# A change to a kernel

A Trainium2 kernel in raw Bass. Each change is traced through the code before it is run; then its result is given, and at the end why.

## The inputs

From the reference program:

~~~python
D_MODEL = 2048
BATCH = 1
SEQ = 256
DEPTH = 1
N_MIXERS = 2
N_HEADS = 16
HEAD_DIM = 128
N_KV_GROUPS = 4
HEADS_PER_GROUP = N_HEADS // N_KV_GROUPS
CMP_BLOCK = 32
CMP_STRIDE = 16
CMP_HIDDEN = 2 * HEAD_DIM
SEL_BLOCK = 64
SEL_TOPK = 16
WINDOW = 512
Q_BLOCK = 128
N_GATES = 3
KV_WIDTH = N_KV_GROUPS * HEAD_DIM
NSA_IN_COLS = N_HEADS * HEAD_DIM + 6 * KV_WIDTH + N_GATES * N_HEADS
REL_BUCKETS = 32
REL_MAX_DIST = 128
SSM_GROUP = 16
SSM_GROUPS = D_MODEL // SSM_GROUP
SSM_STATE = 64
D_FF = ((8 * D_MODEL + 2) // 3 + 255) // 256 * 256
N_NSA_LAYERS = (DEPTH + N_MIXERS - 1) // N_MIXERS
N_S5_LAYERS = DEPTH // N_MIXERS
RMS_EPS = 1e-6
NEG_INF = -1e30
FORCE_SCORE = 1e9
CHUNK = 64
MLSTM_HEADS = 8
MLSTM_WIDTH = D_MODEL
MLSTM_HEAD_DIM = MLSTM_WIDTH // MLSTM_HEADS
QK_CONV_WIDTH = 4
POOL_GROUPS = 4
POOL_WIDTH = D_MODEL // 2
POOL_GROUP_DIM = POOL_WIDTH // POOL_GROUPS
POOL_WINDOWS = (2, 4, 8, 16)
_drawn_inputs = setup_inputs
def setup_inputs(seed=0):
    out = dict(first_inputs(seed))
    for name, value in second_inputs(seed + 1).items():
        if name != "x":
            out[name + "_2"] = value
    return out
def setup_inputs(seed=0):
    import zlib
    import numpy as np
    out = dict(_drawn_inputs(seed))
    spreads = {}
    factors = {'mix_norm_g': 3.259,
     'cmp_pos_k': 7.917,
     'mlstm_i_bias_2': 64.0,
     'qk_conv_b_2': 8.0,
     'mlstm_norm_w_2': 3.088,
     'ffn_norm_g': 4.253,
     'cmp_pos_v': 2.715}
    for name, (base, spread) in spreads.items():
        noise = np.random.default_rng([zlib.crc32(name.encode()), seed]).standard_normal(out[name].shape)
        drawn = base * np.exp(spread * noise) if base else spread * noise
        out[name] = jnp.asarray(drawn.astype(out[name].dtype))
    for name, factor in factors.items():
        out[name] = (out[name] * factor).astype(out[name].dtype)
    return out
~~~

## The kernel

This version passes the check below. Parts that the changes do not touch are left out, as marked.

~~~python
import math
from contextlib import ExitStack, contextmanager
import numpy as np
import concourse.bass as bass
from concourse import mybir
F32 = mybir.dt.float32
F32R = mybir.dt.float32r
ACT = mybir.ActivationFunctionType
ALU = mybir.AluOpType
P = 128
S = 256
D = 2048
TT = S // P
KT = D // P
# ... lines 15 to 19 left out
FF = 5632
FKT = FF // P
CH = 2 * DH
MH, MD = 8, 256
# ... lines 24 to 27 left out
BLK, FT = 512, 4
HB, HT = BLK // 2, FT // 2
CC = 1024
NB = KT // 2
ND = FKT // 2
RING = 4
AHEAD = 3
NUP = FF // BLK
# ... lines 36 to 41 left out
C_OUT = C_Q + 4 * NB
C_UP = C_OUT + 4 * NB
C_DOWN = C_UP + 2 * NUP * NB
C_ML = C_DOWN + 4 * ND
C_MG = C_ML + 1 + 4 * NML
C_WO = C_MG + 4 * NMG
CHUNKS = C_WO + 4 * NB
NARROW = (C_G1, C_ML + NB)
# ... lines 50 to 61 stand in the diff
TRI = P + S
KC = 16
K1 = KC + S
O_SEL, O_CMP, O_WIN = 0, TRI, TRI + 32
PCOLS = O_WIN + TRI
# ... lines 67 to 69 left out
MIX, FFN, FINAL, PRE = range(4)
WARM_UP = 14
ATT_SLOTS = 12
def real(gi, n):
    return n < HPG and (not isinstance(gi, int) or gi * HPG + n >= 0)
class Pos:
    def __init__(self, base, i=0, n=0):
        if isinstance(i, int):
            base, i, n = base + i * n, 0, 0
        assert n % RING == 0
        self.base, self.i, self.n = base, i, n
    def at(self, j):
        return self.base + j if self.n == 0 else self.i * self.n + (self.base + j)
    def slot(self, j):
        return (self.base + j) % RING
    def lap(self, j):
        lap = (self.base + j) // RING
        return lap if self.n == 0 else self.i * (self.n // RING) + lap
    def exists(self, j):
        return self.n != 0 or self.base + j < CHUNKS
    def after_first_lap(self, j):
        return self.n != 0 or self.base + j >= RING
class Chain:
    def __init__(self, engine, done):
        self.engine, self.done, self.start, self.k, self.i, self.per = engine, done, 0, 0, 0, 0
    def link(self, instruction):
        self.k += 1
        instruction.then_inc(self.done, 1)
        base = self.start + self.k
        self.engine.wait_ge(self.done, base if isinstance(self.i, int) else self.i * self.per + base)
    @contextmanager
    def loop(self, start, end, per):
        self.start, self.k = self.start + self.k, 0
        with self.engine.Fori(start, end) as i:
            self.i, self.per = i, per
            self.start -= start * per
            yield i
            assert self.k == per, (self.k, per)
        self.start, self.k, self.i, self.per = self.start + end * per, 0, 0, 0
def program(nc, d):
    ctx = ExitStack()
    def sb(name, shape, dt=F32, scope=ctx):
        return scope.enter_context(nc.sbuf_tensor(name, shape, dt))
    def sem(name):
        return ctx.enter_context(nc.semaphore(name))
    raw = [sb(f"raw{n}", [P, CC]) for n in range(RING)]
    w_hl = [sb(f"w_hl{n}", [P, 2, CC], F32R) for n in range(RING)]
# ... lines 117 to 120 left out
    gains = sb("gains", [P, 4, KT])
    gain2 = sb("gain2", [P, KT])
    stat = sb("stat", [P, 2, S])
    sq = sb("sq", [P, FT, S])
    cross = sb("cross", [P, HT, S])
    rms = sb("rms", [P, 4, S + TT])
# ... lines 127 to 158 left out
            bias_g = sb("bias_g", [P, HPG, S + TT * NC], scope=s1c)
            top = sb("top", [P, 3, TT], scope=s1c)
            ntop = sb("ntop", [P, 3, TT], scope=s1c)
            total = [sb(f"total{n}", [P, 3, TT], scope=s1c) for n in range(2)]
            share = [sb(f"share{n}", [P, 3, TT], scope=s1c) for n in range(2)]
# ... lines 164 to 171 stand in the diff
        yb_hl = sb("yb_hl", [P, 2 * len(POOLS), 2, S], F32R, scope=s3)
        with ExitStack() as s3a:
            cur = sb("cur", [P, CUR], scope=s3a)
            decay = sb("decay", [P, MH, TRI], scope=s3a)
            emm = sb("emm", [P, TT, MH], scope=s3a)
            head_gain = sb("head_gain", [P, KT], scope=s3a)
# ... lines 178 to 181 left out
            vm = sb("vm", [P, TT, BLK], scope=s3a)
# ... lines 183 to 214 left out
    sets = [ctx.enter_context(nc.psum_tensor(f"set{n}", [P, 2 * BLK], F32)) for n in range(2)]
# ... lines 216 to 219 left out
    hi_ready, lo_ready = sem("hi_ready"), sem("lo_ready")
    chunks_done = sem("chunks_done")
    taken = sem("taken")
# ... lines 223 to 230 left out
    var_ready, rms_ready = sem("var_ready"), sem("rms_ready")
    rel_done, u_ready, u_out, bias_in = sem("rel_done"), sem("u_ready"), sem("u_out"), sem("bias_in")
    gates_sig, gates_done, gates_ready = sem("gates_sig"), sem("gates_done"), sem("gates_ready")
    blk_in_ready, blk_h_ready, blk_ready = sem("blk_in_ready"), sem("blk_h_ready"), sem("blk_ready")
    hid_ready, hid_done, hid_copied, kvc_sum, kvc_ready = sem("hid_ready"), sem("hid_done"), sem("hid_copied"), sem("kvc_sum"), sem("kvc_ready")
    vg_ready, bg_in = sem("vg_ready"), sem("bg_in")
# ... lines 237 to 243 stand in the diff
    yb_made, ybh_ready, yb_ready = sem("yb_made"), sem("ybh_ready"), sem("yb_ready")
    conv_ready, conv_sig, qkv_ready = sem("conv_ready"), sem("conv_sig"), sem("qkv_ready")
    gt_done, g2_pre, g2_log, g2_f, f_done, g_ready, g_row_done, g_row_ready, g_bc_done, decay_arg, decay_ready = (
        sem("gt_done"), sem("g2_pre"), sem("g2_log"), sem("g2_f"), sem("f_done"), sem("g_ready"), sem("g_row_done"),
        sem("g_row_ready"), sem("g_bc_done"), sem("decay_arg"), sem("decay_ready"))
# ... lines 249 to 262 left out
    def sums(unit):
        both = sets[unit % 2][:, :].rearrange("p (f m s) -> p f m s", f=HT, m=2)
# ... lines 265 to 267 left out
    def rows(n, count=FT):
        return row(n).unsqueeze(1).to_broadcast([P, count, S])
    def col(n, t):
        return rms[:, n, S + t:S + t + 1]
    def flat(ap):
        return ap.rearrange("p a b -> p (a b)")
    def parts(at, j):
        w, whole = w_hl[at.slot(j)], raw[at.slot(j)][:, :]
        if at.n == 0 and at.at(j) in NARROW:
            both = w[:, :, :].rearrange("p a c -> p (a c)").rearrange("p (k a c) -> p k a c", k=KT, a=2)
            return both[:, :, 0, :], both[:, :, 1, :], whole.rearrange("p (k c) -> p k c", k=KT)
        return w[:, 0, :], w[:, 1, :], whole
# ... lines 280 to 285 stand in the diff
    def piece(tile, t, q):
        return tile[:, t, q * BLK:(q + 1) * BLK]
    def ml_block(i, b):
        if isinstance(i, int) and i == 0 and b == 0:
# ... lines 290 to 294 left out
    def _(sp):
        def load(c, slot):
            sp.dma_start(raw[slot][:, :], d["weights"][c]).then_inc(raw_ready[slot], 16)
# ... lines 298 to 306 left out
        for n in range(RING):
            sp.wait_ge(lo_ready, n + 1)
# ... lines 309 to 311 left out
        with sp.Fori(2, CHUNKS // RING) as i:
            for n in range(RING):
                sp.wait_ge(lo_ready, i * RING + (n - RING + 1))
                load(i * RING + n, n)
        for c in range(CHUNKS // RING * RING, CHUNKS):
            sp.wait_ge(lo_ready, c - RING + 1)
            load(c, c % RING)
        for t, q, ready, count in ((0, 0, y_ready, 1), (0, 1, y_ready, 2), (0, 2, y2_ready, 1), (0, 3, y2_ready, 2),
                                   (1, 0, y_ready, 3), (1, 1, y_ready, 4), (1, 2, y2_ready, 3), (1, 3, y_ready, 5)):
            sp.wait_ge(ready, count)
# ... lines 322 to 324 left out
    def _(pool):
        own = Chain(pool, pool_own)
# ... lines 327 to 333 left out
        pool.wait_ge(chunks_done, 2)
# ... lines 335 to 346 left out
        def load_bias(gi):
            pool.dma_start(bias_g[:, :, :], bias[:, bass.ds(gi * HPG, HPG), :]).then_inc(bg_in, 16)
        def group(gi, first=False, last_group=False):
# ... lines 350 to 369 left out
        group(0, first=True)
# ... lines 371 to 373 left out
        pool.wait_ge(chunks_done, C_ML)
# ... lines 375 to 379 left out
        with pool.Fori(1, 4) as i:
            pool.wait_ge(cur_free, i)
            g.tensor_copy(dec[:, :, :], decay[:, bass.ds(i * 2, 2), :]).then_inc(dec_ready, 1)
            pool.dma_start(cur[:, :], d["cur"][i]).then_inc(cur_in, 16)
        pool.wait_ge(chunks_done, C_WO)
        pool.dma_start(post_row[:, :], bass.AP(tensor=d["post"].tensor, offset=0, ap=[[0, P], [1, D]])).then_inc(post_in, 16)
# ... lines 386 to 389 left out
    def _(act):
        own = Chain(act, act_own)
        a = nc.scalar.activation
        def split(at, j):
            if not at.exists(j):
                return
            act.wait_ge(raw_ready[at.slot(j)], (at.lap(j) + 1) * 16)
            if at.after_first_lap(j):
                act.wait_ge(chunks_done, at.at(j) - (RING - 1))
            high, _, whole = parts(at, j)
            a(high, whole, ACT.Copy).then_inc(hi_ready, 1)
        def take_cross(done, unit, src, dst):
            act.wait_ge(chunks_done, done)
            if not isinstance(unit, int) or unit > 0:
                act.wait_ge(taken, unit)
            a(dst, src, ACT.Copy).then_inc(crossed, 1)
        def splits(at, count, extras=None, unit=None, the_set=0):
            for j in range(count):
                split(at, j + AHEAD)
                if unit is not None and j == count // 2:
                    take_cross(at.at(j), unit, sums(the_set)[1], cross[:, :, :])
                if extras and j in extras:
                    extras[j]()
            if unit is not None:
                take_cross(at.at(count), unit + 1, sums(the_set + 1)[1], cross[:, :, :])
        def operand(kt, n):
            gain = gain2[:, kt] if n is None else gains[:, n, kt]
            a(x_hl[:, kt, 0, :], h[:, kt, :], ACT.Copy, scale=gain).then_inc(xh_ready, 1)
        def root(n, count):
            act.wait_ge(var_ready, count)
            a(rms[:, n, :], rtmp[:, :], ACT.Sqrt).then_inc(rms_ready, 1)
        def square(dst, src, free, scale=1.0):
            if free is not None:
                act.wait_ge(stats_ready, free)
            return a(dst, src, ACT.Square, scale=scale)
        act.dma_start(gains[:, :, :], d["gains"]).then_inc(gains_in, 16)
# ... lines 426 to 437 left out
        a(w_hl[0][:, 0, 0:BLK], raw[0][:, 0:BLK], ACT.Copy).then_inc(hi_half, 1)
        operand(bass.ds(2, 1), MIX)
        operand(bass.ds(3, 1), MIX)
        a(w_hl[0][:, 0, BLK:], raw[0][:, BLK:], ACT.Copy).then_inc(hi_ready, 1)
# ... lines 442 to 444 left out
        def square_x(n):
            square(x_sq[n], h[:, 4 * n:4 * n + 4, :], None).then_inc(sq_ready, 1)
# ... lines 447 to 451 left out
        for n in range(2):
            def blk_high(n=n):
                act.wait_ge(blk_in_ready, 2 * n + 2)
                a(blk_hl[:, n, :, 0:GROUPS * NC], blk_in[:, :, :, :].rearrange("p l g c -> p l (g c)"),
                  ACT.Copy).then_inc(blk_h_ready, 1)
            splits(Pos(C_KV + 2 * NB, n, NB), NB, {2: blk_high}, B_KV + 4 + 2 * n)
        def gate_sigmoid():
            act.wait_ge(taken, B_G1 + 1)
            a(g_sig[:, :], g_sig[:, :], ACT.Sigmoid).then_inc(gates_sig, 1)
# ... lines 461 to 477 left out
        def take_pt(gi, n):
# ... lines 479 to 485 left out
            a(prob_t[:, 1, :], m[3][:, 0:TRI], ACT.Copy).then_inc(pt_ready, 1)
# ... lines 487 to 500 left out
        with act.Fori(1, GROUPS - 1) as gi:
            splits(Pos(C_Q + NB, gi, NB), NB, attentions(gi), gi * 2 + (B_Q + 2), B_Q)
        def out_operand(n):
            for f in range(FT):
                act.wait_ge(taken, n * 2 + B_OUT if n else B_OUT + 1)
                operand(bass.ds(n * FT + f, 1), FFN)
        def out_square(n):
            square(sq[:, :, :], h[:, bass.ds(n * FT, FT), :], n + 1).then_inc(sq_ready, 1)
        splits(Pos(C_OUT), 2 * NB, attentions(3, ATT_SLOTS + 1) | {15: lambda: out_operand(0)})
        splits(Pos(C_OUT + 2 * NB), NB, {0: lambda: out_square(0), 1: lambda: out_operand(1), 4: lambda: out_square(1)})
# ... lines 511 to 529 stand in the diff
                free = i * 4 + (5 + 2 * b)
# ... lines 531 to 537 stand in the diff
                last = a(dst[:, t, :], by_tokens(i, b)[:, t, :], ACT.Sigmoid, scale=col(PRE, t))
            last.then_inc(done, 1)
        def zg_sigmoid(i):
            at = ml_block(i, 5)[0]
            act.wait_ge(chunks_done, at.at(NB))
            token_sigmoid(i, 5, z_gate, zg_sig)
        def ya_high(i):
            act.wait_ge(yat_done, i + 1)
            for f in range(FT):
                kt = i * FT + f
                last = a(ya_hl[:, kt, 0, :], by_features[:, f, :], ACT.Copy, scale=head_gain[:, kt:kt + 1])
            last.then_inc(yah_ready, 1)
        def mlstm(i, first):
            splits(ml_block(i, 0)[0], NB, {6: lambda: root(FINAL, 3)} if first else
                   {0: lambda: zg_sigmoid(i - 1), 3: lambda: ya_high(i - 1)}, ml_block(i, 0)[1], ml_set(i, 0))
            if first:
                root(PRE, 4)
# ... lines 555 to 557 left out
            a(t2[:, 0:2, :], t1[:, 2:4, :], ACT.Sigmoid).then_inc(z_sig, 1)
# ... lines 559 to 565 left out
            def yb_high():
                act.wait_ge(yb_made, i + 1)
                a(yb_hl[:, bass.ds(i * 2, 2), 0, :], t2[:, 2:4, :], ACT.Copy).then_inc(ybh_ready, 1)
            def conv_sigmoid(n):
                act.wait_ge(conv_ready, i * 2 + (n + 1))
                a(t2[:, :, :], t1[:, :, :], ACT.Sigmoid).then_inc(conv_sig, 1)
# ... lines 572 to 585 left out
            def take_pmt(n):
                act.wait_ge(mpt_done, i * 2 + (n + 1))
                a(pm_t[:, :], m[1][:, 0:TRI], ACT.Copy).then_inc(mpt_ready, 1)
# ... lines 589 to 598 left out
            act.wait_ge(chunks_done, at.at(NB))
# ... lines 600 to 604 left out
        def merge_gate(at, b, dst, done):
            act.wait_ge(chunks_done, at.at(NB))
# ... lines 607 to 609 left out
        def merged_high(i):
            act.wait_ge(mgt_done, i + 1)
            a(m_hl[:, bass.ds(i * FT, FT), 0, :], by_features, ACT.Copy).then_inc(mh2_ready, 1)
# ... lines 613 to 631 left out
        def square_out(n, t):
            if n < 3:
                act.wait_ge(chunks_done, C_WO + (n + 1) * NB)
            elif t == 0:
                act.wait_ge(half_out, 1)
            else:
                act.wait_ge(chunks_done, CHUNKS)
# ... lines 639 to 642 left out
        def scale_out(t, q):
            a(piece(y_t, t, q), piece(y_t, t, q), ACT.Copy, scale=post[:, t:t + 1]).then_inc(y_scaled, 1)
# ... lines 645 to 665 left out
    def _(dve):
        own = Chain(dve, dve_own)
        v = nc.vector
        tt, stt = v.tensor_tensor, v.scalar_tensor_tensor
        def split(at, j):
# ... lines 671 to 673 left out
            high, low, whole = parts(at, j)
            tt(low, whole, high.bitcast(F32), ALU.subtract).then_inc(lo_ready, 1)
        def splits(at, count, extras=None, urgent=None, half=None):
            for j in range(count):
                if urgent and j in urgent:
                    urgent[j]()
                split(at, j + AHEAD)
                if half and j == count // 2:
                    dve.wait_ge(chunks_done, at.at(count // 2))
                    half()
                if extras and j in extras:
                    extras[j]()
            dve.wait_ge(chunks_done, at.at(count))
        def psum(number):
            return sets[number % 2][:, :].rearrange("p (f s) -> p f s", f=FT)
        def summed(dst, unit, the_set, no_cross):
            dve.wait_ge(crossed, unit + (1 - no_cross))
            return tt(dst, sums(the_set)[0], cross[:, :, :], ALU.add)
        def halves(dst):
            return [dst[:, h * HT:(h + 1) * HT, :] for h in range(2)]
# ... lines 694 to 698 left out
        def variance(count, bank=0, width=S + TT):
            dve.wait_ge(stats_sum, count)
            own.link(v.tensor_scalar(rtmp[:, 0:width], m[bank][:, 0:width], 1.0 / D, EPS, ALU.mult, ALU.add))
            v.reciprocal(rtmp[:, 0:width], rtmp[:, 0:width]).then_inc(var_ready, 1)
# ... lines 703 to 721 left out
        def add_squares(src, k, count, first):
            dve.wait_ge(sq_ready, count)
            own.link(tt(src[:, 0:2, :], src[:, 0:2, :], src[:, 2:4, :], ALU.add))
            if first:
                last = tt(stat[:, k, :], src[:, 0, :], src[:, 1, :], ALU.add)
            else:
                own.link(tt(src[:, 0, :], src[:, 0, :], src[:, 1, :], ALU.add))
                last = tt(stat[:, k, :], stat[:, k, :], src[:, 0, :], ALU.add)
            last.then_inc(stats_ready, 1)
        def take(unit, the_set, no_cross, dst, norm, scale=None):
# ... lines 732 to 736 left out
        def take_block(at, unit, the_set, no_cross, dst, norm, scale=None, free=None, **steps):
            low, high = halves(dst)
            def take_low():
                if free:
                    dve.wait_ge(*free)
                take(unit, the_set, no_cross, low, norm, scale)
            splits(at, NB, half=take_low, **steps)
            take(unit + 1, the_set + 1, no_cross, high, norm, scale)
# ... lines 745 to 775 left out
        for n in range(2):
# ... lines 777 to 785 left out
            def blk_low(n=n):
                dve.wait_ge(blk_h_ready, n + 1)
                tt(blk_hl[:, n, :, LOW:], blk_in[:, :, :, :].rearrange("p l g c -> p l (g c)"),
                   blk_hl[:, n, :, 0:GROUPS * NC].bitcast(F32), ALU.subtract).then_inc(blk_ready, 1)
            def take_keys(half, n=n):
# ... lines 791 to 796 left out
                tt(dst, dst, rows(MIX, HT).rearrange(split_in_two, t=TT), ALU.mult).then_inc(taken, 1)
# ... lines 798 to 831 left out
        def compressed():
# ... lines 833 to 837 left out
            for t in range(TT):
                low = slice(t * HALF_ROWS + 2 * PART, t * HALF_ROWS + 3 * PART)
# ... lines 840 to 868 left out
        def make_share(gi, n):
# ... lines 870 to 876 left out
            tt(share[n % 2][:, :, :], total[n % 2][:, :, :],
               gate[:, bass.ds(head, 1), :, :].rearrange("p a b t -> p (a b) t"), ALU.mult).then_inc(share_ready, 1)
        def make_parts(gi, n):
# ... lines 880 to 890 left out
            tt(part[1], pr_c, part[0].bitcast(F32), ALU.subtract).then_inc(parts_ready, 1)
        def take_head(gi, n):
            head = gi * HPG + n
            dve.wait_ge(o_done, head + 1)
            halves = "p (t s) -> p t s"
            src = m[1][:, 0:S].rearrange(halves, t=TT)[:, :, ::-1]
            high = o_hl[:, bass.ds(head, 1), 0, :].rearrange("p a (t s) -> p (a t) s", t=TT)
            low = o_hl[:, bass.ds(head, 1), 1, :].rearrange("p a (t s) -> p (a t) s", t=TT)
            own.link(v.tensor_copy(high, src))
            tt(low, src, high.bitcast(F32), ALU.subtract).then_inc(o_ready, 1)
# ... lines 901 to 913 left out
        take_block(Pos(C_Q + NB), B_Q + 2, B_Q, NO_CROSS_Q, q_t[:, :, ::-1], MIX, q_scale,
                   extras=heads_out(0), urgent=softmaxes(0))
        with own.loop(1, GROUPS - 1, 5 * HPG + 2) as gi:
            take_block(Pos(C_Q + NB, gi, NB), gi * 2 + (B_Q + 2), B_Q, NO_CROSS_Q, q_t[:, :, ::-1], MIX, q_scale,
                       extras=heads_out(gi), urgent=softmaxes(gi))
        def add_to_h(number, kts):
            own.link(tt(h[:, kts, :], sums(number)[0], h[:, kts, :], ALU.add))
            tt(h[:, kts, :], sums(number)[1], h[:, kts, :], ALU.add).then_inc(taken, 1)
        def out_operands(n, count):
            dve.wait_ge(taken, count)
            for f in range(FT):
                operand(bass.ds(n * FT + f, 1), FFN, n * FT + (KT + f + 1))
        def out_block(n):
            kts = bass.ds(n * FT, FT)
            tt(h[:, kts, :], psum(B_OUT + n), h[:, kts, :], ALU.add).then_inc(taken, 1)
        def first_out():
            dve.wait_ge(chunks_done, C_OUT + 14)
            out_block(0)
        def h_squares(n):
            return lambda: add_squares(sq, 0, n + 5, n == 0)
        splits(Pos(C_OUT), 2 * NB, heads_out(3, ATT_SLOTS + 1) | {14: first_out, 15: lambda: out_operands(0, B_OUT + 1)},
               softmaxes(3, ATT_SLOTS))
        for n, extras in ((2, {0: lambda: out_block(1), 1: lambda: out_operands(1, B_OUT + 2), 2: h_squares(0), 5: h_squares(1)}),
                          (3, {1: lambda: out_operands(2, B_OUT + 4), 5: h_squares(2)})):
            unit = B_OUT + 2 * n - 2
            splits(Pos(C_OUT + n * NB), NB, extras,
# ... lines 940 to 972 stand in the diff
            for f in range(FT):
                operand(bass.ds(j * FT + f, 1), None, 2 * KT + j * FT + f + 1)
        def second_variance():
            dve.wait_ge(rms_ready, 3)
            own.link(tt(rtmp[:, :], rms[:, FINAL, :], rms[:, FINAL, :], ALU.mult))
            own.link(tt(rtmp[:, :], rtmp[:, :], m[1][:, 0:S + TT], ALU.mult))
            own.link(v.tensor_scalar(rtmp[:, :], rtmp[:, :], 1.0 / D, EPS, ALU.mult, ALU.add))
            v.reciprocal(rtmp[:, :], rtmp[:, :]).then_inc(var_ready, 1)
        def z_silu_tokens(i):
            dve.wait_ge(zg_sig, i + 1)
            dve.wait_ge(o_sig, i + 1)
            for t in range(TT):
                last = stt(z_gate[:, t, :], by_tokens(i, 5)[:, t, :], col(PRE, t), z_gate[:, t, :], ALU.mult, ALU.mult)
# ... lines 986 to 997 left out
        def mlstm(i, first):
# ... lines 999 to 1001 left out
            if first:
                splits(at, NB, final_squares(3) | {6: lambda: variance(4), 7: second_variance}, half=lambda: summed(
                    t1[:, 0:2, :], number, the_set, NO_CROSS_ML).then_inc(taken, 1))
                summed(t1[:, 2:4, :], number + 1, the_set + 1, NO_CROSS_ML).then_inc(taken, 1)
                dve.wait_ge(taken, number + 2)
                dve.wait_ge(rms_ready, 4)
                own.link(tt(rms[:, PRE, :], rms[:, PRE, :], rms[:, FINAL, :], ALU.mult))
                tt(t1[:, :, :], t1[:, :, :], rows(PRE), ALU.mult).then_inc(first_normed, 1)
                splits(Pos(C_ML + NB), 1)
                dve.wait_ge(crossed, B_ML + 3 - NO_CROSS_ML)
                own.link(tt(g_fm[:, :], sets[(B_ML + 2) % 2][0:2 * MH, 0:S], cross[0:2 * MH, 0, :], ALU.add))
                tt(g_fm[:, :], sets[(B_ML + 2) % 2][0:2 * MH, S:2 * S], g_fm[:, :], ALU.add).then_inc(taken, 1)
                dve.wait_ge(taken, B_ML + 3)
                tt(g_fm[:, :], g_fm[:, :], rms[0:2 * MH, PRE, 0:S], ALU.mult).then_inc(gates_normed, 1)
            else:
                splits(at, NB, {0: lambda: z_silu_tokens(i - 1), 1: lambda: ya_product(i - 1), 4: lambda: ya_low(i - 1)},
                       half=lambda: take(number, the_set, no_cross, t1[:, 0:2, :], PRE))
# ... lines 1019 to 1022 left out
            def gate_inputs():
# ... lines 1024 to 1028 left out
                stt(g_t[:, 0, :, :], forget, -1.0, forget, ALU.mult, ALU.min).then_inc(g2_pre, 1)
            def log_forget():
                dve.wait_ge(g2_log, 1)
                stt(g_t[:, 0, :, :], g_pre[:, :, MH:2 * MH], 0.0, g_t[:, 1, :, :], ALU.min, ALU.subtract).then_inc(g2_f, 1)
            def cumulated():
# ... lines 1034 to 1036 left out
                tt(g_t[:, 2, :, :], g_pre[:, :, 0:MH], sums, ALU.subtract).then_inc(g_ready, 1)
# ... lines 1038 to 1061 left out
            def pooled():
# ... lines 1063 to 1066 left out
                stt(t2[:, 0:2, :], total, 1.0 / w, t1[:, 0:2, :], ALU.mult, ALU.subtract).then_inc(pool_ready, 1)
# ... lines 1068 to 1073 left out
            def yb_low():
                dve.wait_ge(ybh_ready, i + 1)
                kts = bass.ds(i * 2, 2)
                tt(yb_hl[:, kts, 1, :], t2[:, 2:4, :], yb_hl[:, kts, 0, :].bitcast(F32), ALU.subtract).then_inc(yb_ready, 1)
# ... lines 1078 to 1092 left out
            def silu(dst, b, scale):
                dve.wait_ge(conv_ready, i * 2 + (b + 1))
                dve.wait_ge(conv_sig, i * 2 + (b + 1))
                stt(dst, t1[:, :, :], scale, t2[:, :, :], ALU.mult, ALU.mult).then_inc(qkv_ready, 1)
            def together(*steps):
                return lambda: [step() for step in steps]
            if first:
                extras = {0: together(z_silu, lambda: twice(0)), 1: together(gate_inputs, pooled), 3: log_forget,
                          4: together(take_mixed, cumulated), 6: together(yb_low, row_copy)}
            else:
# ... lines 1103 to 1105 left out
                extras = {k: together(*steps) for k, steps in enumerate(doublings)} | {5: take_mixed, 7: yb_low}
# ... lines 1107 to 1110 left out
            if first:
                args = [lambda k=k: arguments(k) for k in range(MH // 2)]
                extras = taps | {4: args[0], 5: together(q_silu, args[1]), 6: args[2], 7: args[3]}
            else:
                extras = taps | {5: q_silu}
            take_block(*ml_block(i, 2), ml_set(i, 2), no_cross, cq[:, :, 3:S + 3], PRE, free=(conv_ready, i * 2 + 1),
                       extras=extras)
# ... lines 1118 to 1158 left out
        def merged_low(i):
            dve.wait_ge(mh2_ready, i + 1)
            kts = bass.ds(i * FT, FT)
            tt(m_hl[:, kts, 1, :], by_features, m_hl[:, kts, 0, :].bitcast(F32), ALU.subtract).then_inc(m_ready, 1)
# ... lines 1163 to 1196 left out
        def finish(t, q, rows):
            stt(piece(y_t, t, q), piece(y_t, t, q), post[:, t:t + 1], rows, ALU.mult, ALU.add).then_inc(y_ready, 1)
# ... lines 1199 to 1217 left out
        dve.wait_ge(chunks_done, CHUNKS)
# ... lines 1219 to 1226 left out
    def _(pe):
        mm = nc.tensor.matmul
        def await_set(number):
            if isinstance(number, int):
                if number > 1:
                    pe.wait_ge(taken, number - 1)
            else:
                pe.wait_ge(taken, number - 1)
        def block_features(at, j, out, hl, kts, first):
            pe.wait_ge(lo_ready, at.at(j) + 1)
# ... lines 1237 to 1246 left out
        def block_tokens(at, j, out, hl, kts, first):
            pe.wait_ge(lo_ready, at.at(j) + 1)
# ... lines 1249 to 1268 left out
        def unit_features(at, j, out, hl, kts, first, low_first):
            w = w_hl[at.slot(j)]
            tiles = [(k, kt, f) for k, kt in enumerate(kts) for f in range(HT)]
            def high():
                for k, kt, f in tiles:
                    c = slice(k * HB + f * P, k * HB + (f + 1) * P)
                    last = mm(out[:, f * 2 * S:(f + 1) * 2 * S], w[:, 0, c], hl[:, kt, :, :], start=first and k == 0, stop=low_first,
                              skip_group_check=True)
                return last
            def low():
                pe.wait_ge(lo_ready, at.at(j) + 1)
                for k, kt, f in tiles:
                    c = slice(k * HB + f * P, k * HB + (f + 1) * P)
                    last = mm(out[:, f * 2 * S + S:(f + 1) * 2 * S], w[:, 1, c], hl[:, kt, 0, :], start=False,
                              stop=not low_first, skip_group_check=True)
                return last
            if low_first:
                low()
# ... lines 1287 to 1311 stand in the diff
                pe.wait_ge(*wait)
            emit().then_inc(chunks_done, 1)
        def unit(at, j0, number, the_set, n, ready, hl, emit, steps, first_wait=None):
            if first_wait is not None:
                pe.wait_ge(*first_wait)
            else:
                await_set(number)
            for j in range(n):
                kts = range(4 * j, 4 * j + 4)
                chunk(at, j0 + j, ready(kts[-1]) if ready else None,
                      lambda: emit(at, j0 + j, sets[the_set % 2], hl, kts, j == 0, j % 2 == 1))
                if steps and j0 + j in steps:
                    steps[j0 + j]()
        def gemm_tokens(at, the_set, n=NB, ready=None, hl=x_hl, steps=None):
            for j in range(n):
                kts = (2 * j, 2 * j + 1)
                chunk(at, j, ready(kts[1]) if ready else None, lambda: block_tokens(at, j, sets[the_set % 2], hl, kts, j == 0))
                if steps and j in steps:
                    steps[j]()
        def gemm(at, number, the_set, n=NB, ready=None, hl=x_hl, emit=(unit_features, unit_features), steps=None,
                 first_wait=None):
            for half in range(2):
                unit(at, half * (n // 2), number + half, the_set + half, n // 2, ready if half == 0 else None, hl,
                     emit[half], steps, first_wait if half == 0 else None)
        def narrow(at, out):
            pe.wait_ge(lo_ready, at.at(0) + 1)
            w = w_hl[at.slot(0)][:, :, :].rearrange("p a c -> p (a c)")
            for kt in range(KT):
                last = mm(out[:, 0:2 * S], w[:, kt * 2 * LOW:(kt + 1) * 2 * LOW], x_hl[:, kt, :, :], start=kt == 0, stop=kt == KT - 1,
                          skip_group_check=True)
            last.then_inc(chunks_done, 1)
        def operand_ready(count):
            return lambda kt: (x_ready, count + kt + 1)
# ... lines 1345 to 1347 left out
        def relative():
            pe.wait_ge(rel_in, 32)
            pe.wait_ge(consts, 1)
            mm(m[3][0:HEADS, :], rel[:, :], ohd[:, :], start=True, stop=True).then_inc(rel_done, 1)
        def stats(k, bank, count):
            pe.wait_ge(stats_ready, count)
            mm(m[bank][:, 0:S], ones[:, :], stat[:, k, :], start=True, stop=True)
            for t in range(TT):
                last = mm(m[bank][:, S + t:S + t + 1], stat[:, k, t * P:(t + 1) * P], ones[:, 0:1], start=True, stop=True)
            last.then_inc(stats_sum, 1)
        def first_chunk(j):
            at, out = Pos(C_KV), sets[(B_KV + j % 2) % 2]
            w = w_hl[at.slot(j)]
            tiles = [(k, 4 * (j // 2) + k, f) for k in range(4) for f in range(HT)]
# ... lines 1362 to 1370 left out
            pe.wait_ge(lo_ready, j + 1)
            for k, kt, f in tiles:
                c = slice(k * HB + f * P, k * HB + (f + 1) * P)
                last = mm(out[:, f * 2 * S + S:(f + 1) * 2 * S], w[:, 1, c], x_hl[:, kt, 0, :], start=False, stop=True,
                          skip_group_check=True)
            last.then_inc(chunks_done, 1)
# ... lines 1377 to 1382 left out
        await_set(B_G1)
# ... lines 1384 to 1390 left out
        def compression(at, j, out, n, kts):
            pe.wait_ge(lo_ready, at.at(j) + 1)
            w = w_hl[at.slot(j)]
            for k, kt in enumerate(kts):
                last = mm(out, blk_hl[:, n, kt, :], w[:, :, k * CH:(k + 1) * CH], start=kt == 0, stop=kt == CB - 1,
                          skip_group_check=True)
            last.then_inc(chunks_done, 1)
# ... lines 1398 to 1424 left out
        def scores(gi, n):
# ... lines 1426 to 1436 left out
            mm(m[1][:, K1:K1 + P], q0, keys[:, KC + P:K1], start=True, stop=True).then_inc(scores_done, 1)
        def transposes(gi, n):
# ... lines 1439 to 1447 left out
            tr(m[2][0:STACK, TRI:BLK], prob_hl[:, 0:STACK], ident[:, :]).then_inc(pt_done, 1)
        def values(gi, n):
# ... lines 1450 to 1459 left out
            mm(m[1][:, 0:S], v_cg[:, :], prob_ct[:, :], start=False, stop=True).then_inc(o_done, 1)
# ... lines 1461 to 1474 left out
        gemm(Pos(C_Q), B_Q, B_Q, steps={2: hidden, 5: compressed}, first_wait=(taken, B_VC + 1))
        gemm(Pos(C_Q + NB), B_Q + 2, B_Q, steps=attentions(0))
        with pe.Fori(1, GROUPS - 1) as gi:
            gemm(Pos(C_Q + NB, gi, NB), gi * 2 + (B_Q + 2), B_Q, steps=attentions(gi))
        def heads_ready(kt):
            return (o_ready, kt + 1)
        await_set(B_OUT)
        at, slot = Pos(C_OUT), 0
        for block_no, j0, count in ((0, 0, 6), (1, 0, 6), (0, 6, 2), (1, 6, 2)):
            for j in range(j0, j0 + count):
                kts = (2 * j, 2 * j + 1)
                if (block_no, j) == (1, 0):
                    await_set(B_OUT + 1)
                chunk(at, slot, heads_ready(kts[1]),
                      lambda: block_features(at, slot, sets[(B_OUT + block_no) % 2], o_hl, kts, j == 0))
                if slot < ATT_SLOTS:
                    attention(3, slot)
# ... lines 1492 to 1513 stand in the diff
            pe.wait_ge(mpt_ready, i * 2 + 2)
            pe.wait_ge(yb_made, i + 1)
            back_by_features(hn, yat_done)
        def mlstm(i, first):
            at, number = ml_block(i, 0)
            def norms():
                stats(0, 0, 13)
                stats(1, 1, 13)
            gemm(at, number, ml_set(i, 0), ready=operand_ready(2 * KT) if first else None,
                 steps={5: norms} if first else {2: lambda: ya_by_features(i - 1)}, first_wait=None if first else (o_sig, i))
            if first:
                await_set(B_ML + 2)
                narrow(Pos(C_ML + NB), sets[(B_ML + 2) % 2])
# ... lines 1527 to 1542 left out
            def forget_sums():
# ... lines 1544 to 1546 left out
                mm(m[3][:, MH:2 * MH], tri, g_t[:, 0, 1, :], start=False, stop=True).then_inc(f_done, 1)
# ... lines 1548 to 1559 left out
            gemm(ml_block(i, 1)[0], ml_block(i, 1)[1], ml_set(i, 1),
                 steps={1: gate_inputs, 3: mixed, 4: forget_sums, 5: g_rows} if first else {4: mixed})
            gemm(ml_block(i, 2)[0], ml_block(i, 2)[1], ml_set(i, 2),
                 steps={pair: lambda pair=pair: g_broadcast(pair) for pair in range(MH // 2)} if first else None)
            await_set(ml_block(i, 3)[1])
# ... lines 1565 to 1585 left out
            def head_values(n):
# ... lines 1587 to 1594 left out
                mm(out[:, MD:2 * MD], pm_t[:, S:TRI], vm[:, 1, c], start=False, stop=True).then_inc(mh_done, 1)
            await_set(ml_block(i, 4)[1])
            gemm_tokens(ml_block(i, 4)[0], ml_set(i, 4),
                        steps={1: lambda: head_scores(0), 3: lambda: head_transposes(0), 4: lambda: head_values(0),
                               5: lambda: head_scores(1), 7: lambda: head_transposes(1)})
            await_set(ml_block(i, 5)[1])
# ... lines 1601 to 1609 left out
        def merge(i, first):
            for b, (n, hl, ready) in enumerate((
# ... lines 1612 to 1619 left out
                steps = None
                if b == 0:
                    steps = {2: lambda: ya_by_features(3)} if first else {1: lambda: merged_by_features(i - 1)}
# ... lines 1623 to 1637 left out
        for n in range(4):
# ... lines 1639 to 1644 left out
            for j in range(NB if n < 3 else NB - RING):
                kts = (2 * j, 2 * j + 1)
                wait = (m_ready, kts[1] // FT + 1) if n == 0 else None
                chunk(at, j, wait, lambda: block_tokens(at, j, out, m_hl, kts, j == 0))
# ... lines 1649 to 1652 left out
        for j in range(NB - RING, NB):
            pe.wait_ge(lo_ready, at.at(j) + 1)
            last = half_tokens(at, j, out, m_hl, (2 * j, 2 * j + 1), 0, j == NB - 1)
        last.then_inc(half_out, 1)
        for j in range(NB - RING, NB):
            half_tokens(at, j, out, m_hl, (2 * j, 2 * j + 1), 1, j == NB - 1).then_inc(chunks_done, 1)
# ... lines 1659 to 1687 left out
def blocks(w):
    k, n = w.shape
    return w.reshape(k // (2 * P), 2, P, n // BLK, BLK).transpose(3, 0, 2, 1, 4).reshape(n // BLK, k // (2 * P), P, CC)
def halves(w):
    k, n = w.shape
    return w.reshape(k // (4 * P), 4, P, n // BLK, 2, HB).transpose(3, 4, 0, 2, 1, 5).reshape(n // BLK, k // (2 * P), P, CC)
def lay_out(a):
# ... lines 1695 to 1700 left out
    first = halves(part[0])[0].reshape(2, NB // 2, P, CC).transpose(1, 0, 2, 3).reshape(NB, P, CC)
    stream = [first] + [halves(part[n])[0] for n in (1, 2, 4)]
    def gate_chunk(w):
        out = np.zeros((1, P, KT, LOW), np.float32)
        out[0, :, :, :w.shape[1]] = w.reshape(KT, P, w.shape[1]).transpose(1, 0, 2)
        return out.reshape(1, P, CC)
    stream.append(gate_chunk(w_in[:, kvw + 6 * k_width:]))
    for n, name in ((3, "cmp_w1_k"), (5, "cmp_w1_v")):
        compress = a[name][0].reshape(NB, 4, P, CH).transpose(0, 2, 1, 3).reshape(NB, P, CC)
        stream.append(np.stack([blocks(part[n])[0], compress], axis=1).reshape(2 * NB, P, CC))
    stream += list(halves(w_in[:, :kvw]))
# ... lines 1712 to 1718 stand in the diff
    w2 = a["w_in_2"][0]
    at = 0
    cols = {}
    for name, width in (("q", D), ("k", D), ("v", D), ("o", D), ("z", D), ("gates", 2 * MH), ("u", len(POOLS) * PG),
                        ("zb", len(POOLS) * PG), ("ga", D), ("gb", D)):
        cols[name] = w2[:, at:at + width]
        at += width
    big = {n: halves(cols[n]) for n in ("q", "k")} | {n: blocks(cols[n]) for n in ("v", "o", "z", "ga", "gb")}
    for i in range(4):
        uz = np.concatenate([cols["u"][:, i * PG:(i + 1) * PG], cols["zb"][:, i * PG:(i + 1) * PG]], axis=1)
        stream.append(halves(uz)[0])
# ... lines 1730 to 1732 left out
    pa, pb = blocks(a["w_proj_mlstm_2"][0]), blocks(a["w_proj_pool_2"][0])
# ... lines 1734 to 1769 left out
~~~

## The check

Each version is built for the chip and then run in the instruction-level simulator with its race detector on. The run must end, and the outputs must be finite and agree with the reference within bounds. A version can fail by a data race, a semaphore race, a deadlock, NaN or inf, wrong values, a read of memory that it has not written, or a refusal by the build. The simulator fills memory that was never written with NaN and refuses most reads of bytes that still belong to an earlier tile. The race detector takes semaphore waits and drains, with what follows from them, as order. Queue order serves between TensorE's matmuls and transposes, except in the row-tile case below; on another engine it does not order a compute instruction's write after an earlier compute instruction's read, whatever the distance. It also counts as data races, when nothing orders them, two engines on one PSUM bank and 32-partition quadrant, reads included; two matmuls from different row tiles of one tiling mode into one bank and quadrant; and two Pool instructions in which different Q7 cores both read or both write the same 16 partitions, the cores being counted from each operand's start partition. A wait on an engine's compute instruction covers its earlier compute instructions. Most reads of SBUF or PSUM bytes last written under another tensor's name are refused, padding included.

## Change 1, to the kernel above

~~~diff
--- before.py
+++ after.py
@@ -50,12 +50,12 @@
 B_KV, B_G1, B_VC, B_Q = 0, 8, 9, 13
 B_OUT = B_Q + 2 * GROUPS
 B_UP = B_OUT + 6
-B_DOWN = B_UP + 4 * NUP
+B_DOWN = B_UP + 2 * NUP
 B_ML = B_DOWN + 8
 ML_UNITS, ML_PART = (0, 2, 4, 6, 7, 8), 9
 B_MG = B_ML + 1 + 4 * ML_PART
 B_WO = B_MG + 4 * 2
-NO_CROSS_Q, NO_CROSS_UP, NO_CROSS_ML = 2, 8, 16
+NO_CROSS_Q, NO_CROSS_ML = 2, 16 + 2 * NUP
 LOW = 64
 PART, PARTS, HALF_ROWS = 16, 3, 64
 STACK = HALF_ROWS + PARTS * PART
@@ -164,8 +164,9 @@
     with ExitStack() as s2:
         f_lead = sb("f_lead", [P, 32], scope=s2)
         f_hl = sb("f_hl", [P, FKT, 2, S], F32R, scope=s2)
-        f_a = sb("f_a", [P, FT, S], scope=s2)
-        f_b = sb("f_b", [P, FT, S], scope=s2)
+        f_a = sb("f_a", [P, TT, BLK], scope=s2)
+        f_b = sb("f_b", [P, TT, BLK], scope=s2)
+        f_squares = f_a[:, :, :].rearrange("p t c -> p (t c)").rearrange("p (f s) -> p f s", f=FT)
     with ExitStack() as s3:
         ya_lead = sb("ya_lead", [P, 32], scope=s3)
         ya_hl = sb("ya_hl", [P, KT, 2, S], F32R, scope=s3)
@@ -237,7 +238,7 @@
     scores_done, masked, exps_done = sem("scores_done"), sem("masked"), sem("exps_done")
     share_ready, probs_ready, parts_ready = sem("share_ready"), sem("probs_ready"), sem("parts_ready")
     pt_done, pt_ready, o_done, o_ready = sem("pt_done"), sem("pt_ready"), sem("o_done"), sem("o_ready")
-    up_sig, up_prod, fh_ready, f_ready = sem("up_sig"), sem("up_prod"), sem("fh_ready"), sem("f_ready")
+    up_sig, ft_done, fh_ready, f_ready = sem("up_sig"), sem("ft_done"), sem("fh_ready"), sem("f_ready")
     cur_in, cur_free, decay_in = sem("cur_in"), sem("cur_free"), sem("decay_in")
     first_normed, gates_normed = sem("first_normed"), sem("gates_normed")
     z_sig, pool_ready, mix_done = sem("z_sig"), sem("pool_ready"), sem("mix_done")
@@ -280,6 +281,8 @@
     by_features = m_01[:, :].rearrange("p (f s) -> p f s", f=FT)
     def merge_set(b):
         return sets[(B_MG + b) % 2]
+    def up_set(b):
+        return sets[(B_UP + b) % 2][:, :].rearrange("p (t c) -> p t c", t=TT)
     def by_tokens(i, b):
         return sets[ml_set(i, b)][:, :].rearrange("p (t c) -> p t c", t=TT)
     block = ctx.enter_context(nc.Block())
@@ -511,19 +514,24 @@
         splits(Pos(C_OUT + 3 * NB), NB, {1: lambda: out_operand(2), 3: lambda: out_square(2)})
         out_operand(3)
         out_square(3)
+        def up_high(i):
+            act.wait_ge(ft_done, i + 1)
+            a(f_hl[:, bass.ds(i * FT, FT), 0, :], by_features, ACT.Copy).then_inc(fh_ready, 1)
         def up(i, first):
-            splits(Pos(C_UP, i, 2 * NB), NB, {5: lambda: root(FFN, 2)} if first else None, i * 4 + B_UP, B_UP)
-            act.wait_ge(taken, i * 4 + (B_UP + 2))
-            a(f_b[:, :, :], f_a[:, :, :], ACT.Sigmoid).then_inc(up_sig, 1)
-            splits(Pos(C_UP + NB, i, 2 * NB), NB, None, i * 4 + (B_UP + 2), B_UP)
-            act.wait_ge(up_prod, i + 1)
-            a(f_hl[:, bass.ds(i * FT, FT), 0, :], f_b[:, :, :], ACT.Copy).then_inc(fh_ready, 1)
+            at = Pos(C_UP, i, 2 * NB)
+            splits(at, NB, {5: lambda: root(FFN, 2)} if first else {2: lambda: up_high(i - 1)})
+            act.wait_ge(chunks_done, at.at(NB))
+            act.wait_ge(taken, i * 2 + B_UP)
+            for t in range(TT):
+                last = a(f_a[:, t, :], up_set(0)[:, t, :], ACT.Sigmoid, scale=col(FFN, t))
+            last.then_inc(up_sig, 1)
+            splits(Pos(C_UP + NB, i, 2 * NB), NB)
         up(0, True)
         with act.Fori(1, NUP) as i:
             up(i, False)
         for i in range(2):
             for b in range(2):
-                splits(Pos(C_DOWN + b * ND, i, 2 * ND), ND)
+                splits(Pos(C_DOWN + b * ND, i, 2 * ND), ND, {2: lambda: up_high(NUP - 1)} if i == b == 0 else None)
                 act.wait_ge(taken, i * 4 + (B_DOWN + 2 * b + 2))
                 for f in range(FT):
                     operand(bass.ds(i * (2 * FT) + (b * FT + f), 1), None)
@@ -531,7 +539,7 @@
                 square(sq[:, :, :], h[:, bass.ds(i * (2 * FT) + b * FT, FT), :], free).then_inc(sq_ready, 1)
                 for f in range(FT):
                     kt = bass.ds(i * (2 * FT) + (b * FT + f), 1)
-                    last = square(f_a[:, f, :], h[:, kt, :], None, gains[:, FINAL, kt])
+                    last = square(f_squares[:, f, :], h[:, kt, :], None, gains[:, FINAL, kt])
                 last.then_inc(sq_ready, 1)
         def token_sigmoid(i, b, dst, done):
             for t in range(TT):
@@ -940,33 +948,32 @@
                    half=lambda n=n, unit=unit: add_to_h(unit, bass.ds(n * FT, HT)))
             add_to_h(unit + 1, bass.ds(n * FT + HT, HT))
         out_operands(3, B_OUT + 6)
+        def up_low(i):
+            dve.wait_ge(fh_ready, i + 1)
+            kts = bass.ds(i * FT, FT)
+            tt(f_hl[:, kts, 1, :], by_features, f_hl[:, kts, 0, :].bitcast(F32), ALU.subtract).then_inc(f_ready, 1)
         def up(i, first):
+            splits(Pos(C_UP, i, 2 * NB), NB, {1: h_squares(3), 4: lambda: variance(2)} if first else {3: lambda: up_low(i - 1)})
             if first:
-                splits(Pos(C_UP), NB, {1: h_squares(3), 4: lambda: variance(2)}, half=lambda: summed(
-                    f_a[:, 0:HT, :], B_UP, B_UP, NO_CROSS_UP).then_inc(taken, 1))
-                own.link(summed(f_a[:, HT:, :], B_UP + 1, B_UP + 1, NO_CROSS_UP))
                 dve.wait_ge(rms_ready, 2)
-                dve.wait_ge(taken, B_UP + 1)
-                tt(f_a[:, :, :], f_a[:, :, :], rows(FFN), ALU.mult).then_inc(taken, 1)
-            else:
-                take_block(Pos(C_UP, i, 2 * NB), i * 4 + B_UP, B_UP, NO_CROSS_UP, f_a, FFN)
             def gated():
                 dve.wait_ge(up_sig, i + 1)
-                own.link(tt(f_a[:, :, :], f_a[:, :, :], f_b[:, :, :], ALU.mult))
-            take_block(Pos(C_UP + NB, i, 2 * NB), i * 4 + (B_UP + 2), B_UP, NO_CROSS_UP, f_b, FFN, extras={1: gated})
-            dve.wait_ge(taken, i * 4 + (B_UP + 4))
-            tt(f_b[:, :, :], f_b[:, :, :], f_a[:, :, :], ALU.mult).then_inc(up_prod, 1)
-            dve.wait_ge(fh_ready, i + 1)
-            kts = bass.ds(i * FT, FT)
-            tt(f_hl[:, kts, 1, :], f_b[:, :, :], f_hl[:, kts, 0, :].bitcast(F32), ALU.subtract).then_inc(f_ready, 1)
+                for t in range(TT):
+                    last = stt(f_a[:, t, :], up_set(0)[:, t, :], col(FFN, t), f_a[:, t, :], ALU.mult, ALU.mult)
+                last.then_inc(taken, 1)
+            splits(Pos(C_UP + NB, i, 2 * NB), NB, {1: gated})
+            dve.wait_ge(taken, i * 2 + (B_UP + 1))
+            for t in range(TT):
+                last = stt(f_b[:, t, :], up_set(1)[:, t, :], col(FFN, t), f_a[:, t, :], ALU.mult, ALU.mult)
+            last.then_inc(taken, 1)
         up(0, True)
-        with own.loop(1, NUP, 5) as i:
+        with own.loop(1, NUP, 0) as i:
             up(i, False)
         def final_squares(j):
-            return {2: lambda: add_squares(sq, 0, 9 + 2 * j, j == 0), 3: lambda: add_squares(f_a, 1, 10 + 2 * j, j == 0)}
+            return {2: lambda: add_squares(sq, 0, 9 + 2 * j, j == 0), 3: lambda: add_squares(f_squares, 1, 10 + 2 * j, j == 0)}
         for j in range(4):
             unit = B_DOWN + 2 * j
-            splits(Pos(C_DOWN + j * ND), ND, final_squares(j - 1) if j else None,
+            splits(Pos(C_DOWN + j * ND), ND, final_squares(j - 1) if j else {3: lambda: up_low(NUP - 1)},
                    half=lambda unit=unit, j=j: add_to_h(unit, bass.ds(j * FT, HT)))
             add_to_h(unit + 1, bass.ds(j * FT + HT, HT))
             dve.wait_ge(taken, unit + 2)
@@ -1287,25 +1294,6 @@
                 return high()
             high()
             return low()
-        def unit_tokens(at, j, out, hl, kts, first, low_first):
-            w = w_hl[at.slot(j)]
-            tiles = [(k, kt, t) for k, kt in enumerate(kts) for t in range(TT)]
-            pe.wait_ge(lo_ready, at.at(j) + 1)
-            def high():
-                for k, kt, t in tiles:
-                    last = mm(out[:, t * 2 * HB:(t + 1) * 2 * HB], hl[:, kt, 0, t * P:(t + 1) * P], w[:, :, k * HB:(k + 1) * HB],
-                              start=first and k == 0, stop=low_first, skip_group_check=True)
-                return last
-            def low():
-                for k, kt, t in tiles:
-                    last = mm(out[:, t * 2 * HB + HB:(t + 1) * 2 * HB], hl[:, kt, 1, t * P:(t + 1) * P],
-                              w[:, 0, k * HB:(k + 1) * HB], start=False, stop=not low_first, skip_group_check=True)
-                return last
-            if low_first:
-                low()
-                return high()
-            high()
-            return low()
         def chunk(at, j, wait, emit):
             pe.wait_ge(hi_ready, at.at(j) + 1)
             if wait:
@@ -1492,22 +1480,32 @@
                 slot += 1
         for n in (2, 3):
             gemm(Pos(C_OUT, n, NB), B_OUT + 2 * n - 2, B_OUT, hl=o_hl)
-        def up(i, first):
-            gemm(Pos(C_UP, i, 2 * NB), i * 4 + B_UP, B_UP, ready=operand_ready(KT) if first else None,
-                 steps={3: lambda: stats(0, 0, 5)} if first else None)
-            gemm(Pos(C_UP + NB, i, 2 * NB), i * 4 + (B_UP + 2), B_UP)
-        up(0, True)
-        with pe.Fori(1, NUP) as i:
-            up(i, False)
-        with pe.Fori(0, 2) as i:
-            for b in range(2):
-                gemm(Pos(C_DOWN + b * ND, i, 2 * ND), i * 4 + (B_DOWN + 2 * b), B_DOWN, n=ND, hl=f_hl,
-                     ready=(lambda kt: (f_ready, kt // FT + 1)) if b == 0 else None)
         def back_by_features(src, done):
             for f in range(FT):
                 for t in range(TT):
                     last = nc.tensor.transpose(by_features[:, f, t * P:(t + 1) * P], src[:, t, f * P:(f + 1) * P], ident[:, :])
             last.then_inc(done, 1)
+        def up_by_features(i):
+            pe.wait_ge(taken, i * 2 + (B_UP + 2))
+            if isinstance(i, int) and i == 0:
+                pe.wait_ge(var_ready, 2)
+            else:
+                pe.wait_ge(f_ready, i)
+            back_by_features(f_b, ft_done)
+        def up(i, first):
+            await_set(i * 2 + B_UP)
+            gemm_tokens(Pos(C_UP, i, 2 * NB), B_UP, ready=operand_ready(KT) if first else None,
+                        steps={3: lambda: stats(0, 0, 5)} if first else {1: lambda: up_by_features(i - 1)})
+            await_set(i * 2 + (B_UP + 1))
+            gemm_tokens(Pos(C_UP + NB, i, 2 * NB), B_UP + 1)
+        up(0, True)
+        with pe.Fori(1, NUP) as i:
+            up(i, False)
+        for i in range(2):
+            for b in range(2):
+                gemm(Pos(C_DOWN + b * ND, i, 2 * ND), i * 4 + (B_DOWN + 2 * b), B_DOWN, n=ND, hl=f_hl,
+                     ready=(lambda kt: (f_ready, kt // FT + 1)) if b == 0 else None,
+                     steps={1: lambda: up_by_features(NUP - 1)} if i == b == 0 else None)
         def ya_by_features(i):
             pe.wait_ge(ya_made, i + 1)
             pe.wait_ge(mp_ready, i * 2 + 2)
@@ -1712,7 +1710,7 @@
     o = blocks(a["nsa_w_out"][0][:, :2 * BLK])
     stream += [o[0][:6], o[1][:6], o[0][6:], o[1][6:], *halves(a["nsa_w_out"][0][:, 2 * BLK:])]
     up = a["ffn_w_in"][0]
-    gate_part, value_part = halves(up[:, :FF]), halves(up[:, FF:])
+    gate_part, value_part = blocks(up[:, :FF]), blocks(up[:, FF:])
     for j in range(NUP):
         stream += [gate_part[j], value_part[j]]
     stream += list(halves(a["ffn_w_out"][0]))
~~~

### Trace

1. The hunks in order.
 - Constants: `B_DOWN` uses `2 * NUP`, `NO_CROSS_UP` goes, `NO_CROSS_ML` is `16 + 2 * NUP`.
 - `f_a`, `f_b` become `[P, TT, BLK]`, and `f_squares` is a four-row view of `f_a`.
 - Semaphore `up_prod` becomes `ft_done`.
 - `up_set(b)` is a token view of `sets`.
 - ScalarE: `up_high` copies `by_features` into `f_hl`; a sigmoid reads PSUM with `scale=col(FFN, t)`; the up units no longer cross; the squares use the view.
 - VectorE: `up_low`, and two scaled products per trip; loop link count 0.
 - TensorE: `unit_tokens` goes; up uses `gemm_tokens`; `up_by_features` transposes `f_b` into `m_01`; down is unrolled.
 - Host: gate and value weights use `blocks`.

2. Numbering. `B_OUT` = 21, `B_UP` = 27, `NUP` = 11, so `B_DOWN` = 49 (was 71) and `B_ML` = 57 (was 79). All keep their parity. Does `crossed` agree? Before ML it was 79 - 16 - 44 = 19, since the 44 up units crossed. Now 57 - 38 = 19 as well. The shift in `NO_CROSS_ML` is exact.

3. Set reuse. `up_set(0)` is `sets[1]`, `up_set(1)` is `sets[0]`, matching `gemm_tokens(..., B_UP)` and `B_UP + 1`. Trip 0 awaits taken >= 26 and 27; trip 1 awaits 28 and 29; trip 10 awaits 46 and 47. Each covers the previous unit in that set. ScalarE reads set 1 before `up_sig`, and VectorE reads it only after `dve.wait_ge(up_sig, i + 1)`, while TensorE writes set 0. No bank is shared in time.

4. Weights and shapes. `blocks` gives (11, 8, P, CC) with two K tiles per chunk, which fits `kts = (2 * j, 2 * j + 1)`. Sixteen chunks per trip remain, divisible by `RING`. `back_by_features` needs four 128-column pieces of `src[:, t, ...]`; 512 columns supply them. The float32 squares view has 4 x 256 = 2 x 512 elements. The body of `block_tokens` is left out; its other calls take the same `x_hl` and `blocks` chunks.

5. Arithmetic. `col(FFN, t)` is the column that `stats` makes by multiplying `stat` by ones for token tile t. The first product is gate x rms x sigmoid(gate x rms), the second value x rms times it. After transposition this is the old feature layout. Each VectorE instruction has one PSUM tensor, one SBUF tensor and a `[P, 1]` scalar, which the Trainium skill's PSUM page allows (at most one tensor input from PSUM).

6. `f_a`. ScalarE writes it in trip i after `act.wait_ge(taken, i * 2 + B_UP)`: 27, 29, ..., 47. For trip 1 the 29th increment is the value product of trip 0, the last reader of `f_a`. VectorE's own read after its write is held by `dve.wait_ge(taken, i * 2 + (B_UP + 1))`. This closes.

7. `f_b` and `m_01`. The value product of trip 1 overwrites `f_b`. VectorE ran `up_low(0)` before it, which waited for `fh_ready` 1, which followed `ft_done` 1. Ordered. The `var_ready` branch in `up_by_features` is never taken: the calls are `i - 1` from a register loop and 10. Does the first transpose then race with `variance(2)` reading `m[0]`? It waits taken >= 29, and that VectorE increment covers the earlier variance. Closed. Later transposes wait for `f_ready` >= i, covering both readers of the previous result.

8. Deadlock. In trip 1 TensorE stops after chunk 1 for taken 29. VectorE needs only trip 0's chunks to give it. ScalarE runs `up_high(0)` at j = 2, after splitting chunk 5, which needs two chunks done. VectorE runs `up_low(0)` at j = 3. In down, chunks 0 and 1 need `f_ready` 1 and 2; the last transposes follow chunk 1; chunk 10 needs `f_ready` 11, which comes from VectorE at j = 3, after splitting chunk 6. No cycle. `own.loop(1, NUP, 0)` has no link in its body, so `k == 0` holds.

9. The new ScalarE scale operand. Who writes `rms[:, FFN, S:S + TT]`, and what orders the read? The writer is ScalarE: `a(rms[:, n, :], rtmp[:, :], ACT.Sqrt).then_inc(rms_ready, 1)`, called at `{5: lambda: root(FFN, 2)}` in trip 0. The reader is also ScalarE: `ACT.Sigmoid, scale=col(FFN, t)`. VectorE receives `dve.wait_ge(rms_ready, 2)`; ScalarE has no wait on `rms_ready`. With no drain between the two, only a wait that leads back to the root could order it.

10. With C = `C_UP`, ScalarE's order is: split C+8 (hi_ready C+9), root, split C+9, split C+10, wait chunks_done >= C+8, wait taken >= 27, sigmoid.
 - chunks_done C+8: TensorE's chunk C+7 waits hi_ready >= C+8 and lo_ready >= C+8. Hi count C+8 belongs to chunk C+7, split at j = 4, before the root. The VectorE lo of that chunk also precedes `variance(2)`.
 - taken 27 is the last output addition, before the up phase.
 - The split of C+10 waits for its raw load, which follows lo_ready C+7, and for chunks_done C+7. Both are earlier still.
 - VectorE's wait for `rms_ready` comes after its first up splits; its next increments are lo C+11 and later, none awaited by ScalarE before this sigmoid.
 So no chain of semaphores joins root to sigmoid.

11. Do the two copies between suffice? The check takes semaphore waits and drains as order and, among compute instructions, grants queue order to TensorE only. The Trainium skill's VectorE page reports that a ScalarE accumulator output used as the next operation's `scale` is read stale without a semaphore, and that one intervening VectorE operation removes a VectorE hazard. So the values may well be right here, but that gives the detector no semaphore order. Later trips are safe: taken >= 29 follows VectorE's wait on `rms_ready`.

12. The remaining places. `f_squares` is written after taken 51, past all uses of `f_a`. `norms` overwrites `m[0]` and `m[1]` after TensorE's wait for `f_ready` 11. `x_hl` is rewritten in down only after taken 51. All close.

13. Weighing. Numbering, layout, bank use and progress hold. The one open place is trip 0's sigmoid reading the FFN column of `rms` that the same engine wrote two copies earlier, with no wait leading back to the write. It is present on every schedule. The forecast is a data race on `rms`; the doubt is whether the detector lets ScalarE's own queue order a read after a write at that distance.

Verdict before the run: it fails with a data race (chance of passing: 30 in 100).

### Result

The version failed with a data race.

~~~text
RaceCondition: Single-core race (core 0)
READ(rms) without proper synchronization with prior op WRITE(rms) which is Activation instruction #367, but this READ is only synchronized with Activation instructions through #365.
Prior Instruction I-1045 : ACT Activation wait:S[var_ready]>=2 out=[dt.float32@rms_set+258:[[1032, 128], [1, 258]]] in=[dt.float32@rtmp_set:[[258, 128], [1, 258]], 0, 1, 0] func=ActivationFunctionType.Sqrt  update:S[rms_ready]++1
Current Instruction I-1054 : ACT Activation wait:S[taken]>=27 out=[dt.float32@f_a_set:[[1024, 128], [1, 512]]] in=[dt.float32@set1_set:[[1024, 128], [1, 512]], 0, dt.float32@rms_set+514:[[1032, 128], [1, 1]], 0] func=ActivationFunctionType.Sigmoid 
~~~

## Trying a fix

Steps 9 and 10 found this: Activation #367 is the root of `rms[:, FINAL - 1, :]`, that is FFN, and I-1054 the t = 0 sigmoid. Coverage through #365 fits the split of chunk C+7. `token_sigmoid`'s PRE column is ordered by VectorE's wait for `rms_ready` 4.

~~~diff
--- before.py
+++ after.py
@@ -523,4 +523,6 @@
             act.wait_ge(chunks_done, at.at(NB))
             act.wait_ge(taken, i * 2 + B_UP)
+            if first:
+                act.wait_ge(rms_ready, 2)
             for t in range(TT):
                 last = a(f_a[:, t, :], up_set(0)[:, t, :], ACT.Sigmoid, scale=col(FFN, t))
~~~

`rms_ready` reaches 2 only when the FFN root completes, so both trip 0 sigmoids now follow it; later trips inherit that order. The root precedes the wait on ScalarE and needs nothing after it, so no deadlock arises, and the third increment is issued after the wait. What remains is a fault hidden behind the first: the reuse of earlier memory by `f_a`, which ScalarE now writes first, or the left-out body of `block_tokens`. Chance of passing: 85 in 100.

The patched version passed the check.

The pass confirms that a ScalarE wait on `rms_ready` 2 is the order the sigmoid lacked; it shows nothing of a chip, on which the patched version was not run. The root itself raises that count, so this is a cure. Only trip 0 gets the wait, and the whole change stays: token layout, PSUM-side scaling and uncrossed up units. The pass also leaves the feared reuse of memory by `f_a` unsupported.

## Why change 1 failed

The rule is the check's: a semaphore wait or a drain gives order, with what follows from it, and among compute instructions queue order serves only between TensorE's matmuls and transposes, except for two matmuls from different row tiles of one tiling mode into one bank and quadrant.

In the kernel before the change ScalarE's sigmoid in `up` did not read `rms`. VectorE scaled `f_a` after `dve.wait_ge(rms_ready, 2)`, and the sigmoid waited for `taken` >= 29, which that product raised.

Harm on a chip is unclear. The Trainium skill's VectorE page reports a ScalarE accumulator output read stale as the next operation's `scale` without a semaphore; the intervening operation that it names as a remedy is a VectorE one. Here two ScalarE copies lie between the write and the read.

The trace in hindsight. Steps 9 and 10 decided it, and both hold: the scale operand's writer was found on the same engine, and each wait was followed back to work before the root.

Two statements need correcting, neither bearing on the verdict. In step 2, `crossed` before ML was 79 - 16 = 63 in the old kernel; 19 is that count without the 44 up units, so the shift in `NO_CROSS_ML` is still exact. In step 4, the other calls of `block_tokens` do not all take `x_hl`: the printed call for the last output passes `m_hl`.

The doubt in steps 11 and 13, whether ScalarE's queue orders a read after a write two copies earlier, is settled for the detector only: it does not. Step 4 also rested on the left-out body of `block_tokens`. The trace named no second fault, and the patched version's pass agrees with that.

To carry over. When a change makes an engine other than TensorE read an operand that the same engine wrote earlier, such as the per-partition `scale` of a ScalarE activation, check that a semaphore wait, direct or through a chain of waits that leads back to the write, or a drain orders the read after the write, even where only a few instructions lie between.
